# A change to a kernel

A Trainium2 kernel in Tile for eight cores. Each change is traced through the code before it is run; then its result is given, and at the end why.

## The reference

~~~python
import math
import jax, jax.numpy as jnp
from jax import lax
import numpy as np
D_MODEL = 1024
BATCH = 1
SEQ = 256
DEPTH = 2
N_EVEN = (DEPTH + 1) // 2
N_ODD = DEPTH // 2
D_FF = 2816
N_MOD = 9
EPS = 1e-6
ATT_HEADS = 4
ATT_QK_DIM = 64
ATT_V_DIM = 2 * ATT_QK_DIM
QK_COLS = ATT_HEADS * 2 * ATT_QK_DIM
ATT_WIDTH = ATT_HEADS * ATT_V_DIM
Q_BLOCK = 128
POOL_WINDOWS = (2, 4, 8, 16)
POOL_GROUPS = len(POOL_WINDOWS)
POOL_WIDTH = D_MODEL // 2
POOL_GROUP_DIM = POOL_WIDTH // POOL_GROUPS
AB_IN_WIDTH = 2 * QK_COLS + ATT_WIDTH + POOL_WIDTH
MIX_WIDTH = ATT_WIDTH + POOL_WIDTH
CONV_WIDTH = D_MODEL
CONV_K = 3
kernel_name = "hybrid_diffattn_pool_shortconv_macaron_adaln"
def rmsnorm(x, g):
    xf = x.astype(jnp.float32)
    y = xf * lax.rsqrt(jnp.mean(xf * xf, axis=-1, keepdims=True) + EPS)
    return (y * g.astype(jnp.float32)).astype(x.dtype)
def modulated_norm(x, g, shift, scale):
    return rmsnorm(x, g) * (1 + scale) + shift
def swiglu(h, wg, wu, wd):
    return (jax.nn.silu(h @ wg) * (h @ wu)) @ wd
def diff_attention(q1, q2, k1, k2, v, lam):
    b, h, s, _ = q1.shape
    nb = s // Q_BLOCK
    scale = ATT_QK_DIM ** -0.5
    kpos = jnp.arange(s)
    def blocks(q):
        return q.reshape(b, h, nb, Q_BLOCK, q.shape[-1]).transpose(2, 0, 1, 3, 4)
    def one_block(args):
        qa, qb, i = args
        qpos = i * Q_BLOCK + jnp.arange(Q_BLOCK)
        mask = kpos[None, :] <= qpos[:, None]
        def probs(q, k):
            sc = jnp.einsum('bhqd,bhkd->bhqk', q, k).astype(jnp.float32) * scale
            sc = jnp.where(mask, sc, -jnp.inf)
            return jax.nn.softmax(sc, axis=-1)
        w = probs(qa, k1) - lam * probs(qb, k2)
        return jnp.einsum('bhqk,bhkd->bhqd', w.astype(v.dtype), v)
    out = lax.map(one_block, (blocks(q1), blocks(q2), jnp.arange(nb)))
    return out.transpose(1, 2, 0, 3, 4).reshape(b, h, s, v.shape[-1])
def multiscale_pool(u, pool_w, pool_scale):
    b, s, _ = u.shape
    uf = u.astype(jnp.float32).reshape(b, s, POOL_GROUPS, POOL_GROUP_DIM)
    cs = jnp.cumsum(uf, axis=1)
    t = jnp.arange(s)
    outs = []
    for g, w in enumerate(POOL_WINDOWS):
        csg = cs[:, :, g]
        lagged = jnp.pad(csg, ((0, 0), (w, 0), (0, 0)))[:, :s]
        cnt = jnp.minimum(t + 1, w).astype(jnp.float32)[None, :, None]
        outs.append((csg - lagged) / cnt - uf[:, :, g])
    d = jnp.stack(outs, axis=2)
    y = jnp.einsum('bsgc,gcd->bsgd', d, pool_w.astype(jnp.float32))
    y = y.reshape(b, s, POOL_WIDTH) * pool_scale.astype(jnp.float32)
    return y.astype(u.dtype)
def attn_pool_mixer(h, layer_idx, w_in, qk_g, lq1, lk1, lq2, lk2, subln_g, pool_w, pool_scale, w_out):
    b, s, _ = h.shape
    proj = h @ w_in
    q, k, v, u = jnp.split(proj, [QK_COLS, 2 * QK_COLS, 2 * QK_COLS + ATT_WIDTH], axis=-1)
    q = rmsnorm(q.reshape(b, s, ATT_HEADS, 2, ATT_QK_DIM), qk_g[0]).transpose(0, 2, 3, 1, 4)
    k = rmsnorm(k.reshape(b, s, ATT_HEADS, 2, ATT_QK_DIM), qk_g[1]).transpose(0, 2, 3, 1, 4)
    v = v.reshape(b, s, ATT_HEADS, ATT_V_DIM).transpose(0, 2, 1, 3)
    lam_init = 0.8 - 0.6 * math.exp(-0.3 * layer_idx)
    f32 = jnp.float32
    lam = (jnp.exp(jnp.sum(lq1.astype(f32) * lk1.astype(f32)))
           - jnp.exp(jnp.sum(lq2.astype(f32) * lk2.astype(f32))) + lam_init)
    o = diff_attention(q[:, :, 0], q[:, :, 1], k[:, :, 0], k[:, :, 1], v, lam)
    o = rmsnorm(o, subln_g) * (1 - lam_init)
    o = o.transpose(0, 2, 1, 3).reshape(b, s, ATT_WIDTH)
    p = multiscale_pool(u, pool_w, pool_scale)
    return jnp.concatenate([o, p], axis=-1) @ w_out
def short_conv_mixer(h, w_in, conv_w, w_out):
    b_gate, c_gate, xin = jnp.split(h @ w_in, 3, axis=-1)
    v = c_gate * xin
    s = v.shape[1]
    vp = jnp.pad(v, ((0, 0), (CONV_K - 1, 0), (0, 0)))
    y = conv_w[0] * vp[:, 0:s]
    for j in range(1, CONV_K):
        y = y + conv_w[j] * vp[:, j:j + s]
    return (b_gate * y) @ w_out
def setup_float32(seed: int = 0) -> dict:
    key = jax.random.key(0)
    ks = jax.random.split(key, 24)
    f32 = jnp.float32
    def nrm(k, shape, scale):
        return jax.random.normal(k, shape, f32) * scale
    D = D_MODEL
    return {
        "x": nrm(ks[0], (BATCH, SEQ, D), 1.0),
        "c": nrm(ks[1], (BATCH, D), 1.0),
        "norm_g": 1.0 + nrm(ks[2], (DEPTH, 3, D), 0.05),
        "w_ada": nrm(ks[3], (DEPTH, D, N_MOD * D), D ** -0.5),
        "b_ada": nrm(ks[4], (DEPTH, N_MOD * D), 0.02),
        "ffn_wg": nrm(ks[5], (DEPTH, 2, D, D_FF), D ** -0.5),
        "ffn_wu": nrm(ks[6], (DEPTH, 2, D, D_FF), D ** -0.5),
        "ffn_wd": nrm(ks[7], (DEPTH, 2, D_FF, D), D_FF ** -0.5),
        "w_in_ab": nrm(ks[8], (N_EVEN, D, AB_IN_WIDTH), D ** -0.5),
        "qk_norm_g": 1.0 + nrm(ks[9], (N_EVEN, 2, ATT_QK_DIM), 0.05),
        "lambda_q1": nrm(ks[10], (N_EVEN, ATT_QK_DIM), 0.1),
        "lambda_k1": nrm(ks[11], (N_EVEN, ATT_QK_DIM), 0.1),
        "lambda_q2": nrm(ks[12], (N_EVEN, ATT_QK_DIM), 0.1),
        "lambda_k2": nrm(ks[13], (N_EVEN, ATT_QK_DIM), 0.1),
        "subln_g": 1.0 + nrm(ks[14], (N_EVEN, ATT_V_DIM), 0.05),
        "pool_w": nrm(ks[15], (N_EVEN, POOL_GROUPS, POOL_GROUP_DIM, POOL_GROUP_DIM), POOL_GROUP_DIM ** -0.5),
        "pool_scale": 1.0 + nrm(ks[16], (N_EVEN, POOL_WIDTH), 0.1),
        "w_out_ab": nrm(ks[17], (N_EVEN, MIX_WIDTH, D), MIX_WIDTH ** -0.5),
        "w_in_c": nrm(ks[18], (N_ODD, D, 3 * CONV_WIDTH), D ** -0.5),
        "conv_w": nrm(ks[19], (N_ODD, CONV_K, CONV_WIDTH), CONV_K ** -0.5),
        "w_out_c": nrm(ks[20], (N_ODD, CONV_WIDTH, D), CONV_WIDTH ** -0.5),
    }
def reference_float32(x, c, norm_g, w_ada, b_ada, ffn_wg, ffn_wu, ffn_wd, w_in_ab, qk_norm_g,
              lambda_q1, lambda_k1, lambda_q2, lambda_k2, subln_g, pool_w, pool_scale,
              w_out_ab, w_in_c, conv_w, w_out_c):
    b = x.shape[0]
    c_act = jax.nn.silu(c)
    for l in range(DEPTH):
        mod = (c_act @ w_ada[l] + b_ada[l]).reshape(b, N_MOD, 1, D_MODEL)
        sh1, sc1, g1, sh2, sc2, g2, sh3, sc3, g3 = [mod[:, i] for i in range(N_MOD)]
        h = modulated_norm(x, norm_g[l, 0], sh1, sc1)
        x = x + 0.5 * g1 * swiglu(h, ffn_wg[l, 0], ffn_wu[l, 0], ffn_wd[l, 0])
        h = modulated_norm(x, norm_g[l, 1], sh2, sc2)
        if l % 2 == 0:
            e = l // 2
            m = attn_pool_mixer(h, l, w_in_ab[e], qk_norm_g[e], lambda_q1[e], lambda_k1[e],
                                lambda_q2[e], lambda_k2[e], subln_g[e], pool_w[e],
                                pool_scale[e], w_out_ab[e])
        else:
            o = l // 2
            m = short_conv_mixer(h, w_in_c[o], conv_w[o], w_out_c[o])
        x = x + g2 * m
        h = modulated_norm(x, norm_g[l, 2], sh3, sc3)
        x = x + 0.5 * g3 * swiglu(h, ffn_wg[l, 1], ffn_wu[l, 1], ffn_wd[l, 1])
    return x
_drawn_inputs = setup_float32
def setup_float32(seed=0):
    import zlib
    import numpy as np
    out = dict(_drawn_inputs(seed))
    spreads = {}
    factors = {'qk_norm_g': 4.14, 'lambda_q1': 8.0, 'lambda_q2': 3.016, 'subln_g': 2.844}
    for name, (base, spread) in spreads.items():
        noise = np.random.default_rng([zlib.crc32(name.encode()), seed]).standard_normal(out[name].shape)
        drawn = base * np.exp(spread * noise) if base else spread * noise
        out[name] = __import__('jax').numpy.asarray(drawn.astype(out[name].dtype))
    for name, factor in factors.items():
        out[name] = (out[name] * factor).astype(out[name].dtype)
    return out
def setup_inputs():
    return {k: jnp.asarray(v).astype(jnp.bfloat16) for k, v in setup_float32(0).items()}
def reference(**inputs):
    out = reference_float32(**{k: v.astype(jnp.float32) for k, v in inputs.items()})
    return jax.tree.map(lambda v: v.astype(jnp.bfloat16), out)
~~~

## The kernel

This version passes the check below. Parts that the changes do not touch are left out, as marked.

~~~python
import math
import numpy as np
import ml_dtypes
import concourse.bass as bass
from concourse import mybir
BF = mybir.dt.bfloat16
F32 = mybir.dt.float32
ALU = mybir.AluOpType
AF = mybir.ActivationFunctionType
AX = mybir.AxisListType
GROUPS = [list(range(8))]
ALL = ("core_a", "core_b", "hbm")
EPS = 1e-6
LAM_INIT = 0.8 - 0.6 * math.exp(-0.3 * 0)
NEG = -1e30
ENG = mybir.EngineType
C_MASK, C_MSA, C_MSB, C_MPB, C_BLK, C_STK, C_END = 0, 256, 320, 384, 448, 576, 640
def _const_tables():
    tab = np.zeros((8, 128, C_END), np.float32)
    p = np.arange(128)[:, None]
    for pid in range(8):
# ... lines 22 to 25 left out
        tab[pid, :, C_MASK + 128:C_MASK + 256] = np.where(c <= tq, 0.0, NEG)
# ... lines 27 to 29 left out
        tab[pid, :, C_MSA:C_MSA + 64] = np.where(win, 1.0 / np.minimum(t + 1, w), 0.0) - (p == t)
        tab[pid, :, C_MSB:C_MSB + 64] = np.where(win, 1.0 / w, 0.0) - (p == t)
        tab[pid, :, C_MPB:C_MPB + 64] = np.where(p - 128 > t - w, 1.0 / w, 0.0)
        tab[pid, :, C_BLK:C_BLK + 128] = (p // 64) == (c // 64)
        tab[pid, :, C_STK:C_STK + 64] = (p % 64) == i
    return tab.astype(ml_dtypes.bfloat16), np.eye(128).astype(ml_dtypes.bfloat16)
# ... lines 36 to 48 left out
def kernel(tc, ins, outs):
# ... lines 50 to 52 left out
    j64 = (nc.vector.partition_id() % 2) * 64
# ... lines 54 to 56 left out
    with tc.sbuf_pool(name="wt", bufs=1) as W, tc.sbuf_pool(name="sb", bufs=2) as S, \
            tc.psum_pool(name="pu", bufs=3) as PU, tc.psum_pool(name="pd", bufs=1) as PD, \
            tc.psum_pool(name="pm", bufs=3) as PM, \
            tc.manual_schedule(engines={ENG.PE, ENG.DVE, ENG.Activation, ENG.Pool, ENG.SP}):
        V, A, T = nc.vector, nc.scalar, nc.tensor
        mm = T.matmul
# ... lines 63 to 81 left out
        def p_dn(l, f):
            for k in range(3):
                rows = 128 if k < 2 else 96
                piece(0.78, wd[l, f][0:rows, k, :], ins["ffn_wd"][l, f, k * 128:k * 128 + rows])
        def p_ada(l, i0, i1):
            for i in range(i0, i1):
                piece(0.78, wa[l][:, i * 1024:i * 1024 + 1024],
                      ins["w_ada"][l, bass.ds(pid * 128, 128), i * 1024:i * 1024 + 1024])
# ... lines 90 to 97 left out
        for ci in (1, 0, 2, 3):
            p_sq((wqk if ci < 2 else wvu)[:, :, ci % 2, :], wab[:, :, ci, bass.ds(h128, 128)])
# ... lines 100 to 110 left out
        for ci in (1, 2, 0):
            p_sq(wc[:, :, ci, :], wcv[:, :, ci, bass.ds(pid * 128, 128)])
# ... lines 113 to 116 left out
        def feed(depth):
            ds = []
            for i, (t, out, in_) in enumerate(pieces):
                d = ld(out=out, in_=in_)
                k = 4 if i < 10 else depth
                if len(ds) >= k:
                    tc.add_manual_dep(d.ins, ds[-k].ins.name, sync_dep, reason="load pacing")
                ds.append(d)
        ad = A.dma_start
# ... lines 126 to 138 left out
        pd(out=pr1[0:18, :], in_=ins["b_ada"].rearrange("l (i m p) -> (l i) (m p)", i=9, m=8)[:, bass.ds(gpid * 128, 128)])
        w0c = W.tile([128, 8, 2, 128], BF, name="w0c")
        w0v = ins["w_ada"][0].rearrange("(p t) (i m n) -> p t i (m n)", t=8, i=9, m=8)
        for i in range(2):
            ld(out=w0c[:, :, i, :], in_=w0v[:, :, i, bass.ds(pid * 128, 128)])
# ... lines 144 to 147 left out
        tab = W.tile([128, C_END], BF, name="tab")
        pieces.insert(4, (0.05, ccol[:], ins["c"].rearrange("o p -> p o")[bass.ds(pid * 128, 128), :]))
        pieces.insert(11, (0.4, tab[:], tab_d[bass.ds(pid, 1), :, :].rearrange("o p f -> (o p) f")))
# ... lines 151 to 157 left out
        feed(3)
        ident = idt[:]
        blk = tab[:, C_BLK:C_BLK + 128]
        wide = W.tile([128, 512], BF, name="wide")
        V.memset(wide[:], 1.0)
        ones = wide[:, 0:128]
        def warm(dst, n):
            d = dst.rearrange("p a b -> p (a b)") if len(dst.shape) == 3 else dst
            for _ in range(n):
                mm(d, ones, wide[:, 0:d.shape[1]], start=True, stop=True)
        negh = W.tile([128, 1], F32, name="negh")
# ... lines 169 to 174 stand in the diff
        V.memset(coef[:], 1.0)
        class Exchange:
            def __init__(self, stream, dsts):
                self.cm = tc.collective(replica_groups=GROUPS, shared_outs=dsts, sems=len(dsts), stream=stream)
                self.cc, self.i = self.cm.__enter__(), 0
            def send(self, dst, src, kind, pattern):
                r = self.cc.sems[self.i]
                self.i += 1
                inc = self.cc.remote_dma_broadcast_einops(dst, src, remote_sem=r, **{kind: pattern})
                self.cc.wait_inc(r, inc, acquire=[dst])
                if self.i == len(self.cc.sems):
# ... lines 186 to 194 left out
        spin = PU.tile([128, 512], F32, tag="u", name="spin")
        warm(spin[:], 8)
        cf = W.tile([128, 9], F32, name="cf")
        A.activation(cf[:, 0:8], c8[:], AF.Silu)
        chl = W.tile([128, 9, 2], BF, name="chl")
        split((chl[:, 0:8, 0], chl[:, 0:8, 1]), cf[:, 0:8])
        par = W.tile([128, 64], F32, name="par")
        identf = W.tile([128, 128], F32, name="identf")
        pt_ps = PM.tile([128, 32], BF, tag="m")
        x32 = W.tile([128, 2, 128], F32, name="x32")
        xps = [PM.tile([128, 128], BF, tag="m", name="xp") for hb in range(2)]
        for hb in range(2):
            T.transpose(xps[hb][:], xr[:, hb, :], ident)
            V.tensor_copy(x32[:, hb, :], xps[hb][:])
        V.tensor_copy(identf[:], ident)
        T.transpose(pt_ps[:], pr1[:], ident[0:32, 0:32])
        V.tensor_copy(par[:, 0:32], pt_ps[:])
        modv = [W.tile([128, 9], F32, name=f"modv{l}") for l in range(2)]
        avec, gvec, shv = {}, {}, {}
        def derive(l, i0, i1, tmp):
            def v0():
                V.tensor_tensor(modv[l][:, i0:i1], tmp, par[:, l * 9 + i0:l * 9 + i1], ALU.add)
            def v1():
                for s in range(3):
# ... lines 219 to 239 stand in the diff
            for i in range(n):
                for m in range(8):
                    col = (i0 + i) * 1024 + m * 128
                    mm(ps[:, m, i, :], wa[l][:, col:col + 128], chl[:, 8, :], start=True, stop=True)
            return ps
        def mods_pack(ps, dst, n):
            f = S.tile([128, 8, n], F32, tag=f"msum{n}", bufs=1, name="msum")
            V.tensor_reduce(f[:], ps[:], AX.X, ALU.add)
            V.tensor_copy(dst[:, :, 0:n], f[:])
            V.tensor_tensor(dst[:, :, n:2 * n], f[:], dst[:, :, 0:n], ALU.subtract)
        def mods_get(l, i0, i1, src):
            n = i1 - i0
            tmp = S.tile([128, n], F32, tag=f"mtmp{l}{i0}", bufs=1, name="mtmp")
            def v():
                V.tensor_reduce(tmp[:], src().rearrange("p s (z i) -> p i s z", z=2), AX.XY, ALU.add)
            return [v] + derive(l, i0, i1, tmp[:])
        ST = ("A", "B")
        class Half:
            pass
        nop = lambda: None
        hv = [Half(), Half()]
        for h_ in hv:
            h_.msg, h_.rn, h_.yq = None, [], []
        def open_ex(stream, what):
            dsts = []
            for w in what.split():
                if w[0] == "m":
                    dsts.append(mrcv[:])
                    continue
                h = hv["AB".index(w[1])]
                n = w[1]
                if w[0] == "r":
                    h.rn.append((S.tile([128, 8, 136], BF, tag="rcv" + n, name="rcv" + n), 128 + int(w[2:] or 0)))
                    dsts.append(h.rn[-1][0][:, :, 0:h.rn[-1][1]])
                elif w[0] == "y":
                    h.yq.append(S.tile([128, 8, 131], BF, tag="y" + n, name="y" + n))
                    dsts.append(h.yq[-1][:])
                else:
                    h.fin = S.tile([128, 8, 128], BF, tag="y" + n, name="fin" + n)
                    dsts.append(h.fin[:])
            ex[0] = Exchange(stream, dsts)
        def y_sq(hb):
            h = hv[hb]
            h.sq = S.tile([128, 128], BF, tag="sq", name="sq")
            A.activation(h.sq[:], x32[:, hb, :], AF.Square)
        def y_msg(hb, l, s):
            h = hv[hb]
            if h.msg is None:
                h.msg = S.tile([128, 131], BF, tag=f"ymsg{hb}", name="ymsg")
            V.tensor_scalar(h.msg[:, 0:128], x32[:, hb, :], avec[l, s][:], None, ALU.mult)
            V.tensor_copy(h.msg[:, 128:130], shv[l, s][:])
        def y_sum(hb):
            h = hv[hb]
            if h.msg is None:
                h.msg = S.tile([128, 131], BF, tag=f"ymsg{hb}", name="ymsg")
            sp = PM.tile([128, 1], F32, tag="m", name="sp")
            mm(sp[:], h.sq[:], ones[:, 0:1], start=True, stop=True)
            V.tensor_scalar(h.msg[:, 130:131], sp[:], 1.0 / 1024, EPS / 8, ALU.mult, ALU.add)
        def y_send(hb):
            h = hv[hb]
            h.yn = h.yq.pop(0)
            allgather(h.yn[:], h.msg[:])
            h.msg = None
        def norm(hb):
            h = hv[hb]
            h.y = h.yn
            ss = S.tile([128, 1], F32, tag="ss")
            V.tensor_reduce(ss[:], h.y[:, :, 130], AX.X, ALU.add)
            h.rc = S.tile([128, 1], F32, tag=f"rc{hb}")
            nc.gpsimd.tensor_tensor(h.rc[:], ss[:], negh[:], ALU.pow)
        def norm_bcast(hb):
            h = hv[hb]
            rp = PM.tile([128, 128], F32, tag="m")
            mm(rp[:], h.rc[:].broadcast_to([128, 128]), identf[:], start=True, stop=True)
            h.rb = S.tile([128, 128], F32, tag=f"rb{hb}")
            A.copy(h.rb[:], rp[:])
# ... lines 316 to 339 stand in the diff
                if hb == 0:
                    V.tensor_reduce(b[0:rows, mt, :], ps[0:rows, :, 128:130], AX.X, ALU.add)
                V.tensor_tensor(t[0:rows], ps[0:rows, :, 0:128], rb2(hb, rows, 2), ALU.mult)
# ... lines 343 to 350 stand in the diff
            h = hv[hb]
# ... lines 352 to 373 stand in the diff
            assert w_ == 128 + n
            alltoall(h.rcv[:, :, 0:128 + n], snd[:, :, 0:128 + n])
        def update(l, s, hb, ps):
            V.scalar_tensor_tensor(x32[:, hb, :], ps, gvec[l, s][:], x32[:, hb, :], ALU.mult, ALU.add)
        def reduce(hb):
            h = hv[hb]
# ... lines 380 to 452 stand in the diff
            return lnv
        def rs_exp(lnv, cols, tag):
            r = S.tile([128, cols], F32, tag=f"rs{tag}", name="rsv")
            A.activation(r[:], lnv[:], AF.Exp, scale=-0.5)
            return r
        def ab_qk(hb, ci, k0=0, k1=8):
            h = hv[hb]
            n = 130 if hb == 0 else 128
            if ci == 1 and k0 == 0:
                h.qk = PU.tile([128, 2, 132], F32, tag="u", name="qk")
                if hb == 0:
                    warm(h.qk[:], 2)
            for k in range(k0, k1):
                mm(h.qk[:, ci, 0:n], wqk[:, k, ci, :], h.y[:, k, 0:n], start=k == 0, stop=k == 7)
        def ab_vu(hb):
            h = hv[hb]
            h.vu = PU.tile([128, 256], F32, tag="u", name="vu")
            for k in range(8):
                mm(h.vu[:], h.y[:, k, 0:128], wvu[:, k].rearrange("p c n -> p (c n)"), start=k == 0, stop=k == 7)
        def ab_bias_mm():
            h = hv[0]
            h.bps = PM.tile([128, 2], F32, tag="m", name="bps")
            for k in range(8):
                mm(h.bps[:], wvu[:, k, 0, :], h.y[:, k, 128:130], start=k == 0, stop=k == 7)
        def ab_bias():
            V.tensor_reduce(bv[:], hv[0].bps[:], AX.X, ALU.add)
            V.tensor_tensor(bv[:], bv[:], lam1[:], ALU.mult)
        def ab_t(hb):
            h = hv[hb]
            if hb == 0:
                V.tensor_reduce(bqk[:], h.qk[:, :, 128:130], AX.X, ALU.add)
            t = h.qt = S.tile([128, 2, 128], F32, tag="qkt", name="qkt")
            V.tensor_tensor(t[:], h.qk[:, :, 0:128], rb2(hb, 128, 2), ALU.mult)
            h.sqk = S.tile([128, 192], BF, tag="sqk", name="sqk")
            h.tq = S.tile([128, 64], F32, tag="tq", name="tq")
# ... lines 488 to 498 stand in the diff
            V.scalar_tensor_tensor(kt[:, hb, :], h.qt[:, 1, :], bqk[:, 1:2], h.rq[:, 64:192], ALU.add, ALU.mult)
            V.scalar_tensor_tensor(h.qh[:], h.tq[:], gg[:], h.rq[:, 0:64], ALU.mult, ALU.mult)
# ... lines 501 to 510 stand in the diff
                mm(h.sc[rr, :], h.qh[rr, :], ktf[rr, 0:nk], start=True, stop=True)
        def ab_sm(hb):
            h = hv[hb]
# ... lines 514 to 520 stand in the diff
            A.activation(h.pe[:], sm[:], AF.Exp, bias=nmx[:], scale=-1.0, accum_out=h.den[:])
        def ab_cm(hb):
            h = hv[hb]
            rd = S.tile([128, 1], F32, tag="rd", name="rden")
# ... lines 525 to 543 stand in the diff
            mm(h.pp[:], wpool[:], h.ds[:], start=True, stop=True)
# ... lines 545 to 553 stand in the diff
            V.tensor_copy(h.wt[:, 0:hb + 1, :], wp[:, 0:hb + 1, :])
        def ab_op(hb):
            h = hv[hb]
            op = PM.tile([128, 64], F32, tag="m", name="op")
            for b in range(hb + 1):
                mm(op[:], vt[:, b, 0, :], h.wt[:, b, :], start=b == 0, stop=b == hb)
            h.so = S.tile([128, 64], BF, tag="so", name="so")
            A.activation(h.so[:], op[:], AF.Square, bias=bv[:])
            h.og = S.tile([128, 64], F32, tag="og", name="og")
            V.tensor_scalar(h.og[:], op[:], bv[:], gs[:], ALU.add, ALU.mult)
        def ab_sp2(hb):
            h = hv[hb]
            sp2 = PM.tile([128, 64], F32, tag="m", name="sp2")
            mm(sp2[:], ones, h.so[:], start=True, stop=True)
            h.lno = rs_ln(sp2[:], 128, 64, "o")
        def ab_omsg(hb):
            h = hv[hb]
            ro = rs_exp(h.lno, 64, "o")
            V.tensor_tensor(h.omsg[:, 0:64], h.og[:], ro[:], ALU.mult)
            h.rcv = h.rn.pop(0)[0]
            allgather(h.rcv[:, :, 0:128], h.omsg[:])
        def ab_out2(hb):
            h = hv[hb]
            h.ups = PM.tile([128, 512], F32, tag="m", name="rd")
            for k in range(8):
                part, hd = k // 4, k % 4
                mm(h.ups[:, 0:128], woab[:, k, :], h.rcv[:, 2 * hd:2 * hd + 2, part * 64:part * 64 + 64],
                   start=k == 0, stop=k == 7)
        bc = W.tile([128, 3], F32, name="bc")
        dcw = W.tile([128, 3, 128], BF, name="dcw")
        def c_params():
            for jj in range(3):
                V.tensor_scalar(dcw[:, jj, :], ident, par[:, 32 + jj:33 + jj], None, ALU.mult)
# ... lines 587 to 593 stand in the diff
                if gi == 0:
                    warm(ps[:], 2)
                h.cps.append(ps)
                for q, ci in enumerate(grp):
                    for k in range(8):
                        mm(ps[:, q, 0:n], wc[:, k, ci, :], h.y[:, k, 0:n], start=k == 0, stop=k == 7)
                if gi == 0:
                    norm_bcast(hb)
        def c_t(hb, gi):
            h = hv[hb]
            ps, g0, ng = ((h.cps[0], 1, 2), (h.cps[1], 0, 1))[gi]
            if gi == 0:
                h.ct = S.tile([128, 3, 128], F32, tag="ct", name="ct")
            if hb == 0:
                V.tensor_reduce(bc[:, g0:g0 + ng], ps[:, 0:ng, 128:130], AX.X, ALU.add)
            V.tensor_tensor(h.ct[:, g0:g0 + ng, :], ps[:, 0:ng, 0:128], rb2(hb, 128, ng), ALU.mult)
            if gi == 0:
                h.xi = S.tile([128, 128], F32, tag="cxi", name="cxi")
                A.activation(h.xi[:], h.ct[:, 2, :], AF.Identity, bias=bc[:, 2:3])
        def c_v(hb):
            h = hv[hb]
            o = 2 + hb * 128
            V.scalar_tensor_tensor(vbuf[:, o:o + 128], h.ct[:, 1, :], bc[:, 1:2], h.xi[:], ALU.add, ALU.mult)
        def c_conv(hb):
            h = hv[hb]
            h.cv = PM.tile([128, 128], F32, tag="m", name="cv")
            o = hb * 128
            for jj in range(3):
                mm(h.cv[:], dcw[:, jj, :], vbuf[:, o + jj:o + jj + 128], start=jj == 0, stop=jj == 2)
        def c_omsg(hb):
            h = hv[hb]
            h.omsg = S.tile([128, 128], BF, tag=f"omsg{hb}", name="omsg")
            V.scalar_tensor_tensor(h.omsg[:], h.ct[:, 0, :], bc[:, 0:1], h.cv[:], ALU.add, ALU.mult)
            h.rcv = h.rn.pop(0)[0]
            allgather(h.rcv[:, :, 0:128], h.omsg[:])
        def c_out(hb):
            h = hv[hb]
            h.ups = PM.tile([128, 512], F32, tag="m", name="rd")
# ... lines 632 to 645 stand in the diff
            def __init__(self, l, s, hb, mm_=reduce):
                nl, ns = (l, s + 1) if s < 2 else (l + 1, 0)
                self.red = lambda: mm_(hb)
                def upd():
                    update(l, s, hb, hv[hb].ups[:, 0:128])
                    y_sq(hb)
                self.upd = upd
                self.ym = lambda: y_msg(hb, nl, ns)
                self.ysum = lambda: y_sum(hb)
                self.ysend = lambda: y_send(hb)
            def all(self):
                return self.red, self.upd, self.ym, self.ysum, self.ysend
        def rget(l, i0, i1, hb):
            h = hv[hb]
            return mods_get(l, i0, i1, lambda: h.rcv[:, :, 128:128 + 2 * (i1 - i0)])
        mrcv = S.tile([128, 8, 8], BF, tag="mrcv", bufs=1)
# ... lines 662 to 667 stand in the diff
            y_sq(hb)
        for hb in range(2):
            y_sum(hb)
        for i in range(2):
# ... lines 672 to 678 stand in the diff
            v()
        for hb in range(2):
            y_msg(hb, 0, 0)
# ... lines 682 to 700 stand in the diff
        sB.red()
        sB.upd()
# ... lines 703 to 709 stand in the diff
        ab_pool2(0)
        ab_sm(0)
        ab_pool3(0)
        ab_pool4(0)
        ab_cm(0)
# ... lines 715 to 721 stand in the diff
        ab_sp2(0)
        ab_qk(1, 0, 4, 8)
        norm_bcast(1)
# ... lines 725 to 737 stand in the diff
        ab_pool3(1)
        sA.upd()
        sA.ym()
        sA.ysum()
        sA.ysend()
        ab_sm(1)
# ... lines 744 to 769 stand in the diff
        sB.ysend()
        c_omsg(0)
# ... lines 772 to 789 stand in the diff
~~~

## The check

Each version is built for the chip and then run in the instruction-level simulator with its race detector on. The run must end, and the outputs must be finite and agree with the reference within bounds. A version can fail by a data race, a semaphore race, a deadlock, NaN or inf, wrong values, a read of memory that it has not written, or a refusal by the build. The simulator fills memory that was never written with NaN and refuses most reads of bytes that still belong to an earlier tile. Tile gives a tile its slot at its first write; tiles of one tag take their slots in the order in which the code first writes them, while other ready work may be reordered; a deadlock over slots is found when the kernel is built.

## Change 1, to the kernel above

~~~diff
--- before.py
+++ after.py
@@ -169,6 +169,8 @@
         V.memset(negh[:], -0.5)
         epst = W.tile([128, 1], F32, name="epst")
         V.memset(epst[:], EPS)
+        early = W.tile([128, 64], BF, name="early")
+        V.tensor_copy(early[:], wide[:, bass.ds(j64, 64)])
         vbuf = W.tile([128, 258], BF, name="vbuf")
         V.memset(vbuf[:, 0:2], 0.0)
         coef = W.tile([128, 1], F32, name="coef")
@@ -219,21 +221,23 @@
                     if i0 <= 3 * s + 2 < i1:
                         g = gvec[l, s] = W.tile([128, 1], F32, name=f"g{l}{s}")
                         V.tensor_scalar(g[:], modv[l][:, 3 * s + 2:3 * s + 3], 1.0 if s == 1 else 0.5, None, ALU.mult)
+            def v15():
+                for s in range(3):
+                    if i0 <= 3 * s < i1:
+                        v = shv[l, s] = W.tile([128, 2], BF, name=f"sh{l}{s}")
+                        V.tensor_copy(v[:, 0:1], modv[l][:, 3 * s:3 * s + 1])
                 for s in range(3):
                     if i0 <= 3 * s + 1 < i1:
                         a = avec[l, s] = W.tile([128, 1], F32, name=f"a{l}{s}")
                         V.scalar_tensor_tensor(a[:], modv[l][:, 3 * s + 1:3 * s + 2], 1.0,
                                                par[:, 18 + l * 3 + s:19 + l * 3 + s], ALU.add, ALU.mult)
-                for s in range(3):
-                    if i0 <= 3 * s < i1:
-                        v = shv[l, s] = W.tile([128, 2], BF, name=f"sh{l}{s}")
-                        V.tensor_copy(v[:, 0:1], modv[l][:, 3 * s:3 * s + 1])
+                v2()
             def v2():
                 for s in range(3):
                     if i0 <= 3 * s < i1:
                         v = shv[l, s]
                         V.tensor_tensor(v[:, 1:2], modv[l][:, 3 * s:3 * s + 1], v[:, 0:1], ALU.subtract)
-            return [v0, v1, v2]
+            return [v0, v1, v15]
         def mods_mm(l, i0, i1):
             n = i1 - i0
             ps = PM.tile([128, 8, n, 2], F32, tag="m", name="mods")
@@ -316,24 +320,26 @@
         def rb2(hb, rows, n):
             return hv[hb].rb[0:rows].rearrange("p (o f) -> p o f", o=1).broadcast_to([rows, n, 128])
         bias_t = {(l, f): W.tile([128, 3, 2], F32, name=f"bu{l}{f}") for l in range(2) for f in range(2)}
-        def up_mm(l, f, hb, mt, gi):
+        def up_mm(l, f, hb, mt, gi, alone=False):
             h = hv[hb]
             n = 130 if hb == 0 else 128
             rows = 128 if mt < 2 else 96
             if gi == 0:
                 h.ps[mt] = PU.tile([128, 2, 132], F32, tag="u", name="ups")
-                if mt == 0:
-                    warm(h.ps[mt][:], 1)
+            elif alone:
+                h.ps[mt] = PM.tile([128, 2, 132], F32, tag="m", name="ups")
             w = (wg, wu)[gi][l, f]
             for k in range(8):
-                mm(h.ps[mt][0:rows, gi, 0:n], w[:, k, mt * 128:mt * 128 + rows], h.y[:, k, 0:n],
+                mm(h.ps[mt][0:rows, 0 if alone else gi, 0:n], w[:, k, mt * 128:mt * 128 + rows], h.y[:, k, 0:n],
                    start=k == 0, stop=k == 7)
         def up_t(l, f, hb, mt, gi=None):
             h = hv[hb]
             rows = 128 if mt < 2 else 96
-            b, ps = bias_t[l, f], h.ps[mt]
-            t = h.t[mt] = S.tile([128, 2, 128], BF, tag="t", bufs=3, name="t")
-            h.sg[mt] = S.tile([128, 128], BF, tag="sg", bufs=3, name="sg")
+            b = bias_t[l, f]
+            if gi != 1:
+                h.t[mt] = S.tile([128, 2, 128], BF, tag="t", bufs=3, name="t")
+                h.sg[mt] = S.tile([128, 128], BF, tag="sg", bufs=3, name="sg")
+            t, ps = h.t[mt], h.ps[mt]
             def silu():
                 A.activation(h.sg[mt][0:rows], t[0:rows, 0, :], AF.Silu, bias=b[0:rows, mt, 0:1])
             if gi is None:
@@ -343,8 +349,8 @@
                 silu()
             else:
                 if hb == 0:
-                    V.tensor_reduce(b[0:rows, mt, gi:gi + 1], ps[0:rows, gi, 128:130], AX.X, ALU.add)
-                V.tensor_tensor(t[0:rows, gi, :], ps[0:rows, gi, 0:128], h.rb[0:rows], ALU.mult)
+                    V.tensor_reduce(b[0:rows, mt, gi:gi + 1], ps[0:rows, 0, 128:130], AX.X, ALU.add)
+                V.tensor_tensor(t[0:rows, gi, :], ps[0:rows, 0, 0:128], h.rb[0:rows], ALU.mult)
                 if gi == 0:
                     silu()
         def up_act(l, f, hb, mt):
@@ -352,22 +358,30 @@
             rows = 128 if mt < 2 else 96
             V.scalar_tensor_tensor(h.act[0:rows, mt, :], h.t[mt][0:rows, 1, :], bias_t[l, f][0:rows, mt, 1:2],
                                    h.sg[mt][0:rows], ALU.add, ALU.mult)
-        def down(l, f, hb, mods=None):
+        def down(l, f, hb, mods=None, ysum=lambda: None, ysend=lambda: None, nxt=None):
             h = hv[hb]
             w = wd[l, f]
             n = 2 * (mods[2] - mods[1]) if mods else 0
             snd = S.tile([128, 8, 136], BF, tag=f"snd{hb}")
             dn = [PD.tile([128, 4, 128], F32, tag=f"d{q}", name=f"d{q}") for q in range(2)]
-            if mods:
-                mp = mods_mm(*mods)
             for ks in ((0, 1), (2,)):
                 for m in range(8):
                     for k in ks:
                         rows = 128 if k < 2 else 96
                         mm(dn[m // 4][:, m % 4, :], w[0:rows, k, m * 128:m * 128 + 128], h.act[0:rows, k, :],
                            start=k == 0 and m % 4 == 0, stop=k == 2, skip_group_check=True)
-            if mods:
-                mods_pack(mp, snd[:, :, 128:128 + n], n // 2)
+                    if k == 1 and m == 3:
+                        ysum()
+                        ysend()
+                if k == 1:
+                    if mods:
+                        mp = mods_mm(*mods)
+                    up_t(l, f, hb, 2, 1)
+                    up_act(l, f, hb, 2)
+                    if mods:
+                        mods_pack(mp, snd[:, :, 128:128 + n], n // 2)
+            if nxt is not None:
+                norm(nxt)
             A.copy(snd[:, 0:4, 0:128], dn[0][:])
             V.tensor_copy(snd[:, 4:8, 0:128], dn[1][:])
             h.rcv, w_ = h.rn.pop(0)
@@ -380,73 +394,75 @@
             h.ups = PM.tile([128, 512], F32, tag="m", name="rd")
             for r in range(8):
                 mm(h.ups[:, 0:128], ident, h.rcv[:, r, 0:128], start=r == 0, stop=r == 7)
-        def ffn_half(l, f, hb, red, upd, ym, ysum, ysend, opn, g_first=False, mods=None, get=(), hooks=()):
+        def ffn_half(l, f, hb, red, upd, ym, ysum, ysend, opn, g_first=False, mods=None, get=(), hooks=(), nxt=None):
             h = hv[hb]
             h.ps, h.t, h.sg = [None] * 3, [None] * 3, [None] * 3
             h.act = S.tile([128, 3, 128], BF, tag=f"act{hb}")
             hooks, get = list(hooks) + [nop] * 3, list(get) + [nop] * 5
-            norm(hb)
             if g_first:
+                norm(hb)
                 for mt in range(3):
                     up_mm(l, f, hb, mt, 0)
                 norm_bcast(hb)
                 for mt in range(3):
-                    up_mm(l, f, hb, mt, 1)
-                    up_t(l, f, hb, mt)
-                for mt in range(3):
-                    up_act(l, f, hb, mt)
-            else:
-                up_mm(l, f, hb, 0, 0)
-                hooks[0]()
-                up_mm(l, f, hb, 0, 1)
-                hooks[1]()
-                up_mm(l, f, hb, 1, 0)
-                hooks[2]()
-                norm_bcast(hb)
-                up_mm(l, f, hb, 1, 1)
-                get[0]()
-                up_t(l, f, hb, 0)
-                get[1]()
-                red()
-                up_t(l, f, hb, 1)
-                get[2]()
-                up_act(l, f, hb, 0)
-                get[3]()
-                upd()
+                    up_mm(l, f, hb, mt, 1, mt == 2)
+                    up_t(l, f, hb, mt, 0 if mt == 2 else None)
+                    if mt == 1:
+                        up_act(l, f, hb, 0)
                 up_act(l, f, hb, 1)
-                ym()
-                up_mm(l, f, hb, 2, 0)
-                up_mm(l, f, hb, 2, 1)
-                ysum()
-                ysend()
-                opn()
-                up_t(l, f, hb, 2)
-                up_act(l, f, hb, 2)
-            down(l, f, hb, mods)
+                down(l, f, hb, mods, nxt=nxt)
+                return
+            up_mm(l, f, hb, 0, 0)
+            hooks[0]()
+            up_mm(l, f, hb, 0, 1)
+            hooks[1]()
+            norm_bcast(hb)
+            up_t(l, f, hb, 0)
+            up_mm(l, f, hb, 1, 0)
+            hooks[2]()
+            up_mm(l, f, hb, 1, 1)
+            get[0]()
+            red()
+            up_t(l, f, hb, 1)
+            get[1]()
+            up_act(l, f, hb, 0)
+            get[2]()
+            upd()
+            up_act(l, f, hb, 1)
+            get[3]()
+            up_mm(l, f, hb, 2, 0)
+            ym()
+            up_t(l, f, hb, 2, 0)
+            up_mm(l, f, hb, 2, 1, True)
+            down(l, f, hb, mods, ysum, lambda: (ysend(), opn()), nxt)
         kt = W.tile([128, 2, 128], F32, name="kt")
         vt = W.tile([128, 2, 2, 128], BF, name="vt")
         bqk = W.tile([128, 2], F32, name="bqk")
         bv = W.tile([128, 1], F32, name="bv")
         lam1 = W.tile([128, 1], F32, name="lam1")
+        lps = W.tile([128, 2], F32, name="lps")
+        le = W.tile([128, 2], F32, name="le")
         gg = W.tile([128, 1], F32, name="gg")
         gs = W.tile([128, 1], F32, name="gs")
-        def mix_params():
+        def mix_params1():
             p2 = PM.tile([128, 32], BF, tag="m")
             T.transpose(p2[:], pr2[:], ident[0:32, 0:32])
             V.tensor_copy(par[:, 32:64], p2[:])
             pl = S.tile([128, 2], BF, tag="lam", bufs=1)
             lv = par[:, 39:43].rearrange("p (a b) -> p a b", b=2)
             V.tensor_tensor(pl[:], lv[:, :, 0], lv[:, :, 1], ALU.mult)
+            V.tensor_tensor(gg[:], par[:, 37:38], par[:, 38:39], ALU.mult)
+            V.tensor_scalar(gs[:], par[:, 36:37], 1.0 - LAM_INIT, None, ALU.mult)
             lp = PM.tile([128, 2], F32, tag="m")
             mm(lp[:], ones, pl[:], start=True, stop=True)
-            le = S.tile([128, 2], F32, tag="lame", bufs=1)
+            V.tensor_copy(lps[:], lp[:])
+        def mix_params2():
             A.preload_act_table_set("natural_log_exp_and_others")
-            A.activation(le[:], lp[:], AF.Exp)
+            A.activation(le[:], lps[:], AF.Exp)
+        def mix_params3():
             V.scalar_tensor_tensor(coef[64:128], le[64:128, 1:2], -LAM_INIT, le[64:128, 0:1], ALU.add, ALU.subtract)
             V.tensor_tensor(lam1[:], le[:, 1:2], le[:, 0:1], ALU.subtract)
-            V.tensor_tensor(gg[:], par[:, 37:38], par[:, 38:39], ALU.mult)
             V.tensor_scalar(lam1[:], lam1[:], 1.0 - LAM_INIT, None, ALU.add)
-            V.tensor_scalar(gs[:], par[:, 36:37], 1.0 - LAM_INIT, None, ALU.mult)
         def rs_ln(ss_ps, n, cols, tag):
             lnv = S.tile([128, cols], F32, tag=f"ln{tag}", name="lnv")
             A.activation(lnv[:], ss_ps, AF.Ln, scale=1.0 / n, bias=epst[:])
@@ -488,11 +504,11 @@
             A.activation(h.sqk[:, 64:192], t[:, 1, :], AF.Square, bias=bqk[:, 1:2])
             V.tensor_scalar(h.tq[:], t[:, 0, bass.ds(j64, 64)], bqk[:, 0:1], None, ALU.add)
             A.activation(h.sqk[:, 0:64], h.tq[:], AF.Square)
-        def ab_rs(hb):
-            h = hv[hb]
-            sp = PM.tile([128, 192], F32, tag="m", name="spq")
-            mm(sp[:], blk, h.sqk[:], start=True, stop=True)
-            h.rq = rs_exp(rs_ln(sp[:], 64, 192, "qk"), 192, "qk")
+        def ab_rs(hb, n):
+            h = hv[hb]
+            sp = fill("m", 192, n, "spq")
+            mm(sp, blk, h.sqk[:], start=True, stop=True)
+            h.rq = rs_exp(rs_ln(sp, 64, 192, "qk"), 192, "qk")
         def ab_qkn(hb):
             h = hv[hb]
             h.qh = S.tile([128, 64], F32, tag="qh", name="qh")
@@ -501,10 +517,10 @@
         def ab_v(hb):
             h = hv[hb]
             V.tensor_scalar(vt[:, hb].rearrange("p c n -> p (c n)"), h.vu[:], h.rc[:], None, ALU.mult)
-        def ab_sc(hb):
+        def ab_sc(hb, n=0):
             h = hv[hb]
             nk = (hb + 1) * 128
-            h.sc = PM.tile([128, nk], F32, tag="m", name="sc")
+            h.sc = fill("m", nk, n, "sc")
             ktf = kt[:].rearrange("p b n -> p (b n)")
             for s in range(2):
                 rr = slice(64 * s, 64 * s + 64)
@@ -514,7 +530,7 @@
             nk = (hb + 1) * 128
             sm = S.tile([128, nk], F32, tag=f"sm{hb}", name="sm")
             nmx = S.tile([128, 1], F32, tag="nmx", name="nmx")
-            V.tensor_tensor_reduce(sm[:], h.sc[:], tab[:, C_MASK + 256 - nk:C_MASK + 256], -0.125, 3e38,
+            V.tensor_tensor_reduce(sm[:], h.sc, tab[:, C_MASK + 256 - nk:C_MASK + 256], -0.125, 3e38,
                                    ALU.add, ALU.min, nmx[:])
             h.pe = S.tile([128, nk], F32, tag=f"pe{hb}", name="pe")
             h.den = S.tile([128, 1], F32, tag=f"den{hb}", name="den")
@@ -525,19 +541,19 @@
             V.reciprocal(rd[:], h.den[:])
             h.cm = S.tile([128, 64], F32, tag="cm", name="cm")
             V.tensor_scalar(h.cm[:], tab[:, C_STK:C_STK + 64], rd[:], coef[:], ALU.mult, ALU.mult)
-        def ab_pool1(hb):
+        def ab_pool1(hb, n=0):
             h = hv[hb]
             h.omsg = S.tile([128, 128], BF, tag=f"omsg{hb}", name="omsg")
-            h.dp = PM.tile([128, 64], F32, tag="m", name="dp")
+            h.dp = fill("m", 64, n, "dp")
             if hb == 0:
-                mm(h.dp[:], vt[:, 0, 1, :], tab[:, C_MSA:C_MSA + 64], start=True, stop=True)
+                mm(h.dp, vt[:, 0, 1, :], tab[:, C_MSA:C_MSA + 64], start=True, stop=True)
             else:
-                mm(h.dp[:], vt[:, 0, 1, :], tab[:, C_MPB:C_MPB + 64], start=True, stop=False)
-                mm(h.dp[:], vt[:, 1, 1, :], tab[:, C_MSB:C_MSB + 64], start=False, stop=True)
+                mm(h.dp, vt[:, 0, 1, :], tab[:, C_MPB:C_MPB + 64], start=True, stop=False)
+                mm(h.dp, vt[:, 1, 1, :], tab[:, C_MSB:C_MSB + 64], start=False, stop=True)
         def ab_pool2(hb):
             h = hv[hb]
             h.ds = S.tile([128, 64], BF, tag="ds", name="ds")
-            V.tensor_copy(h.ds[:], h.dp[:])
+            V.tensor_copy(h.ds[:], h.dp)
         def ab_pool3(hb):
             h = hv[hb]
             h.pp = PM.tile([128, 64], F32, tag="m", name="pp")
@@ -545,9 +561,9 @@
         def ab_pool4(hb):
             h = hv[hb]
             V.tensor_scalar(h.omsg[:, 64:128], h.pp[:], par[:, 35:36], None, ALU.mult)
-        def ab_wp(hb):
-            h = hv[hb]
-            wp = PM.tile([128, 2, 64], F32, tag="m", name="wp")
+        def ab_wp(hb, n):
+            h = hv[hb]
+            wp = fill("m", 128, n, "wp").rearrange("p (a b) -> p a b", b=64)
             for b in range(hb + 1):
                 mm(wp[:, b, :], h.pe[:, b * 128:b * 128 + 128], h.cm[:], start=True, stop=True)
             h.wt = S.tile([128, 2, 64], BF, tag="wt", name="wt")
@@ -587,7 +603,6 @@
         def c_proj(hb):
             h = hv[hb]
             n = 130 if hb == 0 else 128
-            norm(hb)
             h.cps = []
             for gi, grp in enumerate(((1, 2), (0,))):
                 ps = PU.tile([128, 2, 132], F32, tag="u", name="cps")
@@ -632,14 +647,14 @@
             for k in range(8):
                 mm(h.ups[:, 0:128], woc[:, k, :], h.rcv[:, k, 0:128], start=k == 0, stop=k == 7)
         dgl = W.tile([128, 128], BF, name="dgl")
-        def final(hb):
-            h = hv[hb]
-            ps = PM.tile([128, 128], F32, tag="m")
-            mm(ps[:], x32[:, hb, :], identf[:], start=True, stop=False)
+        def final(hb, n):
+            h = hv[hb]
+            ps = fill("m", 128, n, "fps")
+            mm(ps, x32[:, hb, :], identf[:], start=True, stop=False)
             for r in range(8):
-                mm(ps[:], h.rcv[:, r, 0:128], dgl[:], start=False, stop=r == 7)
+                mm(ps, h.rcv[:, r, 0:128], dgl[:], start=False, stop=r == 7)
             msg = S.tile([128, 128], BF, tag=f"omsg{hb}")
-            V.tensor_copy(msg[:], ps[:])
+            V.tensor_copy(msg[:], ps)
             allgather(h.fin[:], msg[:])
             ld(out=outs[0][0, hb * 128:hb * 128 + 128, :], in_=h.fin[:].rearrange("p r f -> p (r f)"))
         class steps:
@@ -662,6 +677,10 @@
         msnd = S.tile([128, 8, 8], BF, tag="msnd", bufs=1)
         def OE(stream, what):
             return lambda: open_ex(stream, what)
+        def fill(tag, cols, n, name):
+            t = PM.tile([128, 512], F32, tag=tag, name=name)
+            warm(t[:], n)
+            return t[:, 0:cols]
         open_ex("P", "yA yB")
         m0 = PU.tile([128, 2, 2], F32, tag="u")
         for hb in range(2):
@@ -672,7 +691,7 @@
             for t in range(8):
                 mm(m0[:, i, :], w0c[:, t, i, :], chl[:, t, :], start=t == 0, stop=t == 7)
             if i == 0:
-                warm(spin[:], 4)
+                warm(spin[:], 2)
         ms0 = S.tile([128, 2], F32, tag="ms0", bufs=1)
         V.tensor_reduce(ms0[:], m0[:], AX.X, ALU.add)
         for v in derive(0, 0, 2, ms0[:]):
@@ -682,19 +701,20 @@
             y_send(hb)
         A.activation(cf[:, 8:9], ccol[:], AF.Silu)
         split((chl[:, 8:9, 0], chl[:, 8:9, 1]), cf[:, 8:9])
-        warm(spin[:], 9)
+        mix_params1()
+        warm(spin[:], 8)
         open_ex("Q", "rA6 yA")
-        ffn_half(0, 0, 0, nop, nop, nop, nop, nop, nop, g_first=True, mods=(0, 2, 5))
-        ffn_half(0, 0, 1, *steps(0, 0, 0).all(), OE("P", "rB yB m rA yA"), get=rget(0, 2, 5, 0))
-        mix_params()
-        norm(0)
+        ffn_half(0, 0, 0, nop, nop, nop, nop, nop, nop, g_first=True, mods=(0, 2, 5), nxt=1)
+        ffn_half(0, 0, 1, *steps(0, 0, 0).all(), OE("P", "rB yB m rA yA"), get=rget(0, 2, 5, 0), nxt=0)
+        mix_params2()
         ab_qk(0, 1)
         ab_qk(0, 0)
         norm_bcast(0)
         ab_vu(0)
         ab_t(0)
         ab_bias_mm()
-        ab_rs(0)
+        mix_params3()
+        ab_rs(0, 2)
         ab_bias()
         ab_v(0)
         sB = steps(0, 0, 1)
@@ -703,7 +723,7 @@
         sB.ym()
         ab_qkn(0)
         ab_pool1(0)
-        ab_sc(0)
+        ab_sc(0, 2)
         sB.ysum()
         sB.ysend()
         mp = mods_mm(0, 5, 9)
@@ -715,7 +735,7 @@
         norm(1)
         mods_pack(mp, msnd[:], 4)
         alltoall(mrcv[:], msnd[:])
-        ab_wp(0)
+        ab_wp(0, 2)
         ab_qk(1, 1)
         ab_op(0)
         ab_qk(1, 0, 0, 4)
@@ -725,13 +745,13 @@
         ab_omsg(0)
         ab_vu(1)
         ab_t(1)
-        ab_rs(1)
+        ab_rs(1, 1)
         for v in mods_get(0, 5, 9, lambda: mrcv[:]):
             v()
         ab_qkn(1)
         ab_v(1)
         sA = steps(0, 1, 0, ab_out2)
-        ab_pool1(1)
+        ab_pool1(1, 3)
         sA.red()
         ab_sc(1)
         ab_pool2(1)
@@ -744,26 +764,27 @@
         open_ex("Q", "rB yB")
         ab_pool4(1)
         ab_cm(1)
-        ab_wp(1)
+        ab_wp(1, 3)
+        norm(0)
         def h0():
             ab_op(1)
         def h1():
             ab_sp2(1)
             ab_omsg(1)
             A.preload_act_table_set("silu_and_others")
-        ffn_half(0, 1, 0, *steps(0, 1, 1, ab_out2).all(), OE("P", "rA6 yA"), mods=(1, 0, 3), hooks=(h0, h1))
-        ffn_half(0, 1, 1, *steps(0, 2, 0).all(), OE("Q", "rB yB"), get=rget(1, 0, 3, 0))
+        ffn_half(0, 1, 0, *steps(0, 1, 1, ab_out2).all(), OE("P", "rA6 yA"), mods=(1, 0, 3), hooks=(h0, h1), nxt=1)
+        ffn_half(0, 1, 1, *steps(0, 2, 0).all(), OE("Q", "rB yB"), get=rget(1, 0, 3, 0), nxt=0)
+        ffn_half(1, 0, 0, *steps(0, 2, 1).all(), OE("P", "rA4 yA"), mods=(1, 3, 5), nxt=1)
+        ffn_half(1, 0, 1, *steps(1, 0, 0).all(), OE("Q", "rB8 yB rA yA"), mods=(1, 5, 9), get=rget(1, 3, 5, 0), nxt=0)
         c_params()
-        ffn_half(1, 0, 0, *steps(0, 2, 1).all(), OE("P", "rA4 yA"), mods=(1, 3, 5))
-        ffn_half(1, 0, 1, *steps(1, 0, 0).all(), OE("Q", "rB8 yB rA yA rB yB"), mods=(1, 5, 9), get=rget(1, 3, 5, 0))
         c_proj(0)
         sB = steps(1, 0, 1)
         gB = rget(1, 5, 9, 1)
         c_t(0, 0)
         sB.red()
+        sB.upd()
         c_t(0, 1)
         c_v(0)
-        sB.upd()
         sB.ym()
         c_conv(0)
         sB.ysum()
@@ -772,18 +793,21 @@
         for v in gB:
             v()
         V.tensor_scalar(dgl[:], ident, gvec[1, 2][:], None, ALU.mult)
+        norm(1)
         c_proj(1)
         sA = steps(1, 1, 0, c_out)
         c_t(1, 0)
         sA.red()
+        sA.upd()
         c_t(1, 1)
         c_v(1)
-        sA.upd()
         sA.ym()
         c_conv(1)
         sA.ysum()
         sA.ysend()
+        open_ex("P", "rB yB")
         c_omsg(1)
-        ffn_half(1, 1, 0, *steps(1, 1, 1, c_out).all(), OE("P", "rA fA rB fB"))
-        ffn_half(1, 1, 1, lambda: final(0), nop, nop, nop, nop, nop)
-        final(1)
+        norm(0)
+        ffn_half(1, 1, 0, *steps(1, 1, 1, c_out).all(), OE("Q", "rA fA rB fB"), nxt=1)
+        ffn_half(1, 1, 1, lambda: final(0, 0), nop, nop, nop, nop, nop)
+        final(1, 5)
~~~

### Trace

1. The hunks in order:
 - New `early` [128,64] bf16, copied from `wide`.
 - `derive` now returns `[v0, v1, v15]`, with `v2` folded into `v15`.
 - `up_mm` gains `alone`, a "m" tile in place of half a "u" tile.
 - `up_t` creates `t`/`sg` only when `gi != 1`, and reads slot 0 when `gi` is given.
 - `down` takes `ysum`, `ysend` and `nxt`, and does the last up half inside.
 - `ffn_half` is reordered; on its ordinary path `norm` moves to the preceding half's `down` or to the callers.
 - `mix_params` is split in three, with new `lps`, `le`.
 - `fill` makes warmed [128,512] fp32 "m" tiles for `ab_rs`, `ab_sc`, `ab_pool1`, `ab_wp`, `final`.
 - The tail moves `norm`, `c_params`, `upd` and one `OE` split.

2. `early`: `wide` is memset to 1.0 by `V` beforehand, and `j64` is 0 or 64, so columns end at 128 of 512. bf16 from SBUF to SBUF is legal on VectorE. Nothing reads it; it adds 128 bytes a partition. No fault.

3. `derive`: does every consumer still find its vector? For `get=rget(0, 2, 5, 0)` the list is `[v, v0, v1, v15]`. `get[2]` is `v1`, which makes `gvec[0,0]` before `upd()`. `get[3]` is `v15`, which makes `shv[0,1]` column 0, `avec[0,1]`, then column 1 through `v2()`, all before `ym()`. For `rget(1,0,3,0)`, `avec[1,0]` is made at `get[3]`, before `ym`. The order holds.

4. The `up_mm`/`up_t` pair on the ordinary path, mt=2. `up_mm(l, f, hb, 2, 0)` sets `h.ps[2]` to a "u" tile and writes slot 0. `up_t(l, f, hb, 2, 0)` reads `ps[0:rows, 0, ...]` of it: the gate, rows=96. Only then does `up_mm(l, f, hb, 2, 1, True)` set `h.ps[2]` to a "m" tile, slot 0 again. `up_t(..., 2, 1)` in `down` reads slot 0 of that: the up product. The bias columns 0 and 1 follow suit. Correct here.

5. The same pair on the `g_first` path, by hand. First loop, mt=0,1,2: `up_mm(l, f, hb, mt, 0)` makes three "u" tiles and writes gates into slot 0. Second loop, mt=0: `alone` is False, up goes into slot 1 of the same tile, and `up_t` with `gi=None` reads both. mt=1: the same, then `up_act(l, f, hb, 0)`. mt=2: `up_mm(l, f, hb, mt, 1, mt == 2)` runs with `alone=True` and takes `h.ps[mt] = PM.tile(...)`. `h.ps[2]` no longer names the gate tile. Next, `up_t(l, f, hb, mt, 0 if mt == 2 else None)` runs with gi=0 and takes `t, ps = h.t[mt], h.ps[mt]`. This is the "m" tile, whose slot 0 holds h @ `wu`.

6. Question: does anything keep the gate tile reachable? `h.ps[mt]` is the only name; `up_t` fetches it when called, after the overwrite. Nothing closes it. `t[2][0:96, 0, :]` becomes the scaled up product, and `V.tensor_reduce(b[0:rows, mt, gi:gi + 1], ...)` stores the up bias in gate column 0 of `bias_t[0,0]`. `silu()` then applies Silu to up plus up bias. In `down`, `up_t(..., 2, 1)` reads the same "m" tile into slot 1, rightly. So the activation is silu(u)·u instead of silu(g)·u.

7. Extent: `ffn_half(0, 0, 0, ..., g_first=True)` is the first FFN half, on all eight cores. 96 of 352 hidden columns per core, 27 percent, are wrong for tokens 0..127. For hb=1 of the same FFN, `if hb == 0` skips the reduction, so the wrong gate bias in `bias_t[0,0][:, 2, 0]` shifts tokens 128..255 too. The read is of written data, same shape and 96 rows: finite, no NaN, no unwritten byte (columns 128:130 are written as n=130).

8. Could the orphaned gate tile hang a slot? Its accessors are only the matmuls, so its release depends on them alone. "u" holds three: after `spin` and `m0`, ps0 takes the third, and ps1 and ps2 wait on the last `warm(spin...)` and on the `V.tensor_reduce(ms0...)`, both earlier. No cycle.

9. "m" slots on the ordinary path: `rp`, `rd`, alone, `sp`, `mods`. With three slots, `mods` takes `rd`'s, freed by `upd()`, which precedes on VectorE; `sp` takes `rp`'s, freed by `A.copy`. The alone tile is freed by `up_t(...,2,1)`, whose matmuls precede `mods_mm`. No cycle. `fill` tiles are 2 KiB, one bank each: 3 "u", 2 "d", 3 "m" give 8 banks.

10. Moved `norm`: `norm(nxt)` in `down` takes `h.yn`, set by `ysend()` at k==1, m==3, the exchange having been issued before `norm(nxt)`. For the first half `nxt=1` uses the initial `y_send(1)`. `norm(0)` before `ffn_half(0, 1, 0` follows `sA.ysend()`, and `norm(1)` before `c_proj(1)` follows `sB.ysend()`. In the last FFN, `nxt=1` follows `steps(1,1,1)`'s send.

11. Exchange order: Q "rB8 yB rA yA" is consumed by `alltoall`, `sB.ysend`, `c_omsg(0)`, `sA.ysend`; then `open_ex("P", "rB yB")` precedes `c_omsg(1)`, and `OE("Q", "rA fA rB fB")` follows yB. Counts match. The body of `Exchange` after the last send is left out.

12. `mix_params`: `le` is written by `mix_params2` before `mix_params3`, which precedes `ab_bias()` (`lam1`) and `ab_cm` (`coef`). `lps` is copied out of PSUM first. Good.

13. Weighing: the steps show no certain build, ordering or slot fault. The substituted gate is certain on every schedule. 27 percent of the first FFN's hidden columns use the wrong operand for half the tokens, and the residual carries that to the output. The check's bounds are not printed, but an error of this size is far above rounding. The forecast is finite wrong values.

Verdict before the run: it gives wrong values (chance of passing: 4 in 100).

### Result

The version gave wrong values.

~~~text
AssertionError: relative error 6.923018e-01 > 2e-2
assert 0.6923018407423421 < 0.02
~~~

## Trying a fix

Steps 5 and 6 found this fault: the 0.692 against 2e-2 is the `g_first` path's `up_t` with gi=0 reading `h.ps[2]` after `alone=True` rebound it. The repair must read the gate tile after `norm_bcast(hb)` and before that rebinding, as step 4's path does.

~~~diff
--- before.py
+++ after.py
@@ -406,6 +406,9 @@
                 norm_bcast(hb)
                 for mt in range(3):
+                    if mt == 2:
+                        up_t(l, f, hb, mt, 0)
                     up_mm(l, f, hb, mt, 1, mt == 2)
-                    up_t(l, f, hb, mt, 0 if mt == 2 else None)
+                    if mt < 2:
+                        up_t(l, f, hb, mt)
                     if mt == 1:
                         up_act(l, f, hb, 0)
~~~

For mt=2, `up_t` now takes the gate and its bias from the "u" tile, before `h.ps[2]` becomes the "m" tile that `down` reads with gi=1. No tile is added: `rp`, the alone tile and `mods` fit the three "m" slots, and three `t` tiles fit bufs=3. The other order, norm and exchange moves trace correctly. The remaining risk is a second fault masked by the large error or resting on lines left out, which weighs little. Chance of passing: 90 in 100.

The patched version passed the check.

The pass confirms that the early gate read removes the wrong values and that the `down`, `norm`, exchange and `mix_params` changes, tested only together, raise no fault here; the patched version was not run on a chip. The patch cures the fault, adds no wait beyond those that the gate read itself needs, and gives up no part of the change. By the code, keeping the gate and up tiles under separate names in `up_mm` and `up_t` would mend it too, so the read before the rebinding is one repair and not, as the try says, the only one.

## Why change 1 failed

The rule comes from the code: `up_t` looks its tile up in `h.ps[mt]` when it is called, so a rebinding must follow the last read of the old tile through that name. Before the change both products shared one tile, slots 0 and 1, and no rebinding occurred. The wrong read was of written, ordered data, so only the comparison objects. A chip would compute the same wrong product.

The trace in hindsight. Steps 5 and 6 decided it. Step 7's extent holds on recount: 96/352 is 27 percent, and within that FFN the hb=1 half is hit only through the shared gate bias; later the mixers also carry the error of tokens 0..127 into it. The result settles the open point of step 13, whether the error exceeds the bound. The failing run reached the comparison, so the orphaned gate tile of step 8 hung no slot; the patched version reads that tile again. It keeps the changes of steps 9 to 12, so under the simulator those raise no fault. Step 11 left the end of `Exchange.send` open as unprinted, and the forecast's word that the exchange moves trace correctly rests on those lines too.

To carry over. When a change splits one tile in two under a single attribute, list for each path every read through that name against the assignment that rebinds it; here the ordinary path had the right order and the `g_first` path did not.
